# A change to a kernel

A Trainium2 kernel in Tile. Each change is traced through the code before it is run; then its result is given, and at the end why.

## The inputs

From the reference program:

~~~python
D_MODEL = 1024
BATCH = 1
SEQ = 512
DEPTH = 2
GRID_W = 64
CTX_LEN = 256
RET_HEADS = 4
RET_QK_DIM = 64
RET_V_DIM = 128
RET_CHUNK = 128
ATT_HEADS = 4
ATT_KV_HEADS = 2
ATT_HEAD_DIM = 128
ATT_BLOCK = 128
ROPE_THETA = 10000.0
POOL_WINDOWS = (2, 4, 8, 16)
POOL_GROUP_DIM = 128
N_BRANCH = 3
BRANCH_WIDTH = 512
FFN_DIM = 3584
N_EXPERTS = 8
TOP_K = 2
NORM_EPS = 1e-6
GN_EPS = 1e-5
RET_QK_WIDTH = RET_HEADS * RET_QK_DIM
RET_WIDTH = RET_HEADS * RET_V_DIM
ATT_Q_WIDTH = ATT_HEADS * ATT_HEAD_DIM
ATT_KV_WIDTH = ATT_KV_HEADS * ATT_HEAD_DIM
POOL_WIDTH = len(POOL_WINDOWS) * POOL_GROUP_DIM
IN_SPLITS = (RET_QK_WIDTH, RET_QK_WIDTH, RET_WIDTH, RET_WIDTH, ATT_Q_WIDTH, ATT_KV_WIDTH, ATT_KV_WIDTH, POOL_WIDTH, N_BRANCH * D_MODEL)
IN_WIDTH = sum(IN_SPLITS)
kernel_name = 'hybrid_retention_gqa_pool_moe_dit'
~~~

The reference program's inputs, by name, type and shape:

~~~text
x: float32 [1, 512, 1024]
c: float32 [1, 1024]
ctx: float32 [1, 256, 1024]
c_ctx: float32 [1024]
w_ada: float32 [2, 1024, 6144]
b_ada: float32 [2, 6144]
norm_mix: float32 [2, 1024]
norm_ffn: float32 [2, 1024]
w_in: float32 [2, 1024, 6144]
ret_decay: float32 [2, 2, 4]
ret_gn: float32 [2, 512]
attn_qn: float32 [2, 128]
attn_kn: float32 [2, 128]
pool_w: float32 [2, 4, 128, 128]
pool_scale: float32 [2, 512]
w_branch: float32 [2, 3, 512, 1024]
w_out: float32 [2, 1024, 1024]
ffn_w1: float32 [1, 1024, 3584]
ffn_w3: float32 [1, 1024, 3584]
ffn_w2: float32 [1, 3584, 1024]
moe_router: float32 [1, 1024, 8]
moe_router_b: float32 [1, 8]
moe_w1: float32 [1, 8, 1024, 3584]
moe_w3: float32 [1, 8, 1024, 3584]
moe_w2: float32 [1, 8, 3584, 1024]
final_norm: float32 [1024]
~~~

## The kernel

This version passes the check below. Parts that the changes do not touch are left out, as marked.

~~~python
import math
from contextlib import ExitStack
import numpy as np
import concourse.bass as bass
import concourse.tile as tile
from concourse import mybir
from concourse.bass import ds
from concourse._compat import with_exitstack
F32 = mybir.dt.float32
F32R = mybir.dt.float32r
BF = mybir.dt.bfloat16
I32 = mybir.dt.int32
U32 = mybir.dt.uint32
AF = mybir.ActivationFunctionType
OP = mybir.AluOpType
AX = mybir.AxisListType
PSUM = bass.MemoryType.PSUM
DRAM = bass.MemoryType.DRAM
D = 1024
L = 512
C = 256
T0 = L + C
KT = D // 128
F = 3584
FT = F // 128
NE = 8
EPS = 1e-6
# ... lines 28 to 31 left out
class Stream:
    def __init__(self, tc, raws, raw_bufs):
        self.nc, self.raws, self.raw_bufs = tc.nc, raws, raw_bufs
        self.items, self.halves, self.tiles = [], [], {}
# ... lines 36 to 38 left out
    def add(self, src, views):
# ... lines 40 to 58 left out
                t = self.raws[self.n_dma % len(self.raws)].tile([128, 2048], F32, name="raw")
# ... lines 60 to 72 left out
            hi = self.pool.tile([128, 1024], F32R, name="wh")
            lo = self.pool.tile([128, 1024], F32R, name="wl")
# ... lines 75 to 89 left out
def tile_backbone(
# ... lines 91 to 94 left out
    moe_w1, moe_w3, moe_w2, final_norm, tab, out, dbg=None,
):
    nc = tc.nc
    V, A, PE, G, SY = nc.vector, nc.scalar, nc.tensor, nc.gpsimd, nc.sync
    consts = ctx.enter_context(tc.tile_pool(name="consts", bufs=1, reuse_waits="tile"))
    rawp = ctx.enter_context(tc.tile_pool(name="rawp", bufs=2, reuse_waits="tile"))
    small = ctx.enter_context(tc.tile_pool(name="small", bufs=2, reuse_waits="tile"))
    vp = ctx.enter_context(tc.tile_pool(name="vecs", bufs=1, reuse_waits="tile"))
    dram = ctx.enter_context(tc.tile_pool(name="dram", bufs=1, space=DRAM, reuse_waits="tile"))
    def dump(name, ap):
        if dbg is not None and name in dbg:
# ... lines 106 to 113 left out
    def ada_sum(li, j, nv):
        acc = {}
        def use(h):
            def fn(raw):
                if h == 0:
                    acc["t"] = st["adap"].tile([128, 2, 512], F32, name="acc")
# ... lines 120 to 147 left out
    lcp = lc0.enter_context(tc.tile_pool(name="lcp", bufs=1, reuse_waits="tile"))
    diff = lcp.tile([128, 896], F32, name="diff")
    G.iota(diff, pattern=[[1, 896]], base=-384, channel_multiplier=-1, allow_small_or_imprecise_dtypes=True)
    V.tensor_scalar(ident, diff[:, 384:512], 0.0, None, op0=OP.is_equal)
    idp1 = lcp.tile([128, 128], F32, name="idp1")
    V.tensor_scalar(idp1, ident, 1.0, None, op0=OP.add)
# ... lines 154 to 158 left out
    def rsqrt(out_ap, v, n, make=None):
        def tl(nm, dt):
            return make() if make else small.tile([128, n], dt, name=f"rs_{nm}{n}")
        s = tl("s", I32).bitcast(I32)
        V.tensor_scalar(s, v.bitcast(I32), 1, None, op0=OP.logical_shift_right)
        s2 = s if make else tl("t", I32)
        V.tensor_scalar(s2, s, -1, magic, op0=OP.mult, op1=OP.add)
        vh = v if make else tl("v", F32)
        V.tensor_scalar(vh, v, -0.5, None, op0=OP.mult)
        r = s2.bitcast(F32)
        if make:
            a = make()
        for it in range(3):
            if not make:
                a = tl("a", F32)
            V.tensor_mul(a, r, r)
            V.tensor_mul(a, a, vh)
            r1 = out_ap if it == 2 else r if make else tl("r", F32)
            V.scalar_tensor_tensor(r1, a, 1.5, r, op0=OP.add, op1=OP.mult)
            r = r1
    def split(hi, lo, src):
        A.activation(hi, src, AF.Copy)
        V.tensor_sub(lo, src, hi)
# ... lines 182 to 207 left out
    g2b = vp.tile([128, D], F32, name="g2b")
# ... lines 209 to 230 left out
    def ada_sum_unit(li, j, nv):
        def fn(hs):
            acc = hs[1]
# ... lines 234 to 245 left out
    class Mixer:
# ... lines 247 to 361 left out
        def retention(self):
            li, T, mt = self.li, self.T, st["mt"]
            for pr in range(2):
# ... lines 365 to 382 left out
                for h in (2 * pr, 2 * pr + 1):
# ... lines 384 to 416 left out
                    prev = None
                    def scores(kts, q0, q1):
# ... lines 419 to 425 left out
                        for j, kt in enumerate(kts):
# ... lines 427 to 436 left out
                            got.append((sh, sl))
                        return got
                    def values(po, kts, s, n, first, last):
                        for j, kt in enumerate(kts):
                            sh, sl = s[j]
                            PE.matmul(po[:, :n], vh[:, kt], sh[:, :n], start=first and j == 0, stop=False)
                            PE.matmul(po[:, :n], vh[:, kt], sl[:, :n], start=False, stop=False)
                            PE.matmul(po[:, :n], vl[:, kt], sh[:, :n], start=False, stop=last and j == len(kts) - 1)
                    pairs = [(0, 1), (2, 3), (4, 5)]
                    for i, kts in enumerate(pairs):
                        if prev:
                            values(o, pairs[i - 1], prev, L, i == 1, False)
                        prev = scores(kts, 0, L)
                        yield
                    values(o, pairs[2], prev, L, False, True)
                    oT = mt([128, T], F32, "f3")
                    sq = mt([128, T], F32, "f3")
                    A.activation(oT[:, :L], o, AF.Copy)
                    A.activation(sq[:, :L], o, AF.Square)
                    if li == 0:
# ... lines 457 to 460 left out
                        A.activation(oT[:, L:], p[:, 0, :C], AF.Copy)
                        A.activation(sq[:, L:], p[:, 0, :C], AF.Square)
# ... lines 463 to 470 left out
                    V.scalar_tensor_tensor(y[:, :T], oT[:, :T], gnh[li][:, h:h + 1], self.raw.pop(f"rg{h}"), op0=OP.mult, op1=OP.mult)
                    G.dma_start(st["ysp", li][0][h], y[:, :T])
                    yield
            load_y(li, self, 0)
        def attention(self):
            li, T, mt = self.li, self.T, st["mt"]
            kT, vt = {}, {}
            for kv in range(2):
                yield from self.wait(f"sak{kv}", f"av{kv}")
                p = self.to_tokens(self.raw.pop(f"av{kv}"), 6)
                vh = mt([128, 6, 128], F32R, "avh")
                vl = mt([128, 6, 128], F32R, "avl")
                split(vh, vl, p)
# ... lines 484 to 486 left out
                t = self.raw.pop(f"ak{kv}")
# ... lines 488 to 490 left out
                self.rope(t, st["rope_a"], lambda s, x, hi=hi, lo=lo: split(hi[:, s], lo[:, s], x), True)
                kT[kv] = (hi, lo)
                yield
                for h in (2 * kv, 2 * kv + 1):
# ... lines 495 to 498 left out
                    self.rope(self.raw.pop(f"aq{h}"), st["rope_a"], lambda s, x: split(qh[:, s], ql[:, s], x), li == 0)
                    y = mt([128, T], F32, "yt")
                    yield
                    def probs(t):
# ... lines 503 to 506 left out
                        ts = slice(128 * t, 128 * t + 128)
                        for j in range(n // w):
                            ks = slice(k0 + j * w, k0 + j * w + w)
# ... lines 510 to 519 left out
                        A.activation(P[:, :n].rearrange("p (a b) -> p a b", b=w), pv, AF.Exp, bias=nb, scale=rs[:, t:t + 1], accum_out=sm)
# ... lines 521 to 524 left out
                    def turn(pn, ph, pl, j):
                        P, n = pn
                        p = self.to_tokens(P, n)
                        for i in range(n // 2):
                            split(ph[i][:, :, 128 * j:128 * j + 128], pl[i][:, :, 128 * j:128 * j + 128], p[:, 2 * i:2 * i + 2])
                    def weigh(ph, pl, t0):
                        kts = range(6) if t0 < 4 else range(4, 6)
                        p = st["s2"].tile([128, 2, 512], F32, name="s2")
                        for i, kt in enumerate(kts):
                            o = p[:, 0, :256]
                            PE.matmul(o, vt[kv][0][:, kt], ph[i // 2][:, i % 2], start=(i == 0), stop=False)
                            PE.matmul(o, vt[kv][0][:, kt], pl[i // 2][:, i % 2], start=False, stop=False)
                            PE.matmul(o, vt[kv][1][:, kt], ph[i // 2][:, i % 2], start=False, stop=(i == len(kts) - 1))
                        A.activation(y[:, 128 * t0:128 * t0 + 256], p[:, 0, :256], AF.Copy)
                    todo = [t for t in self.tiles]
                    prev, pend = None, None
                    for t in todo:
                        if pend:
                            weigh(*pend)
                            pend = None
                        if prev is not None:
                            if (t - 1) % 2 == 0:
                                pt = [[mt([128, 2, 256], F32R, n) for _ in range(3)] for n in ("pth", "ptl")]
                            turn(prev, *pt, (t - 1) % 2)
                            if (t - 1) % 2:
                                pend = (*pt, t - 2)
                        prev = probs(t)
                        yield
                    turn(prev, *pt, 1)
                    yield
                    weigh(*pt, todo[-1] - 1)
                    G.dma_start(st["ysp", li][1][h], y[:, :T])
                    yield
        def pooling(self):
            li, T, mt = self.li, self.T, st["mt"]
            for g, w in enumerate(WINS):
                yield from self.wait(f"u{g}")
                u = self.raw.pop(f"u{g}")
                if g == 0:
                    pw = mt([128, 4, 128], F32, "pw")
                    SY.dma_start(pw, pool_w[li].rearrange("g c d -> c g d"))
                    pwh = mt([128, 4, 128], F32R, "pwh")
                    pwl = mt([128, 4, 128], F32R, "pwl")
                    split(pwh, pwl, pw)
# ... lines 569 to 589 left out
                split(dh[:, :T], dl[:, :T], d[:, :T])
# ... lines 591 to 593 left out
                for j, (c0, c1) in enumerate(self.chunks):
# ... lines 595 to 598 left out
                    A.activation(y[:, c0:c1], o, AF.Copy, scale=vec[li][:, R_PS + g:R_PS + g + 1])
                G.dma_start(st["ysp", li][2][g], y[:, :T])
# ... lines 601 to 603 left out
    def load_y(li, m, b):
        st["yr"] = st["my"].tile([128, 4, m.T], F32, name="yr")
        G.dma_start(st["yr"], st["ysp", li][b].rearrange("h p t -> p h t"))
    def merge_units(li, m):
# ... lines 608 to 610 left out
        for b in range(3):
            for mq in range(2):
                ws.add(w_branch[li, b].rearrange("(k p) m -> p k m", p=128)[:, :, 512 * mq:512 * mq + 512], V_BR)
                for hf in range(2):
                    def fn(hs, b=b, mq=mq, hf=hf):
                        (wh, wl), = hs
                        mg = st["mg"]
                        if mq == 0 and hf == 0:
                            st["yh"] = [mg.tile([128, T], F32R, name="yh", bufs=5) for _ in range(4)]
                            st["yl"] = [mg.tile([128, T], F32R, name="yl", bufs=5) for _ in range(4)]
                            for k in range(4):
                                split(st["yh"][k], st["yl"][k], st["yr"][:, k])
# ... lines 623 to 625 left out
                        for q in range(2):
                            mt = 4 * mq + 2 * hf + q
                            gt = mg.tile([128, T], F32, name="gt", bufs=3)
                            SY.dma_start(gt, st["gsp", li][8 * b + mt])
                            for c0, c1 in chunks:
                                p = st["mm"].tile([128, 512], F32, name="mm")
                                pv = p[:, :c1 - c0]
                                for k in range(4):
                                    w0 = slice(128 * q, 128 * q + 128)
                                    PE.matmul(pv, wh[:, k, w0], yh[k][:, c0:c1], start=(k == 0), stop=False)
                                    PE.matmul(pv, wh[:, k, w0], yl[k][:, c0:c1], start=False, stop=False)
                                    PE.matmul(pv, wl[:, k, w0], yh[k][:, c0:c1], start=False, stop=(k == 3))
                                mixed = st["mixed"]
                                if b == 0:
                                    V.scalar_tensor_tensor(mixed[:, mt, c0:c1], gt[:, c0:c1], 1.0, pv, op0=OP.add, op1=OP.mult)
                                else:
                                    V.scalar_tensor_tensor(gt[:, c0:c1], gt[:, c0:c1], 1.0, pv, op0=OP.add, op1=OP.mult)
                                    (G if b == 1 else V).tensor_add(mixed[:, mt, c0:c1], mixed[:, mt, c0:c1], gt[:, c0:c1])
                            if b == 2:
                                A.activation(st["hh"][:, mt, :T], mixed[:, mt, :T], AF.Copy, scale=0.5)
                                V.scalar_tensor_tensor(st["hl"][:, mt, :T], mixed[:, mt, :T], 0.5, st["hh"][:, mt, :T], op0=OP.mult, op1=OP.subtract)
                    unit(ph, 1, fn)
    def out_units(li, m):
# ... lines 649 to 651 left out
        def part(mt, i):
            c0, c1, s = parts[i]
            wh, wl = kept[mt]
            p = st["mm"].tile([128, 512], F32, name="mm")
            pv = p[:, :c1 - c0]
            for k in range(KT):
                PE.matmul(pv, wh[:, k], st["hh"][:, k, c0:c1], start=(k == 0), stop=False)
                PE.matmul(pv, wh[:, k], st["hl"][:, k, c0:c1], start=False, stop=False)
                PE.matmul(pv, wl[:, k], st["hh"][:, k, c0:c1], start=False, stop=(k == KT - 1))
            xt = xv(mt, c0, c1)
            V.scalar_tensor_tensor(xt, pv, mod[li][:, s, 16 + mt:17 + mt], xt, op0=OP.mult, op1=OP.add)
# ... lines 663 to 678 left out
    def square_in(mt, c0, c1):
        if mt == 0:
            if c0 == 0:
                st["ssq"] = st["nrm"].tile([128, T0], F32, name="ssq")
            A.activation(st["ssq"][:, c0:c1], xv(0, c0, c1), AF.Square)
        else:
            q = st["nrm"].tile([128, L], F32, name="nt", bufs=3)[:, :c1 - c0]
            A.activation(q, xv(mt, c0, c1), AF.Square)
            V.tensor_add(st["ssq"][:, c0:c1], st["ssq"][:, c0:c1], q)
    def norm_part(s, wait=1, wait2=1):
# ... lines 689 to 692 left out
        later.extend([nothing] * wait + [lambda: got.append(norm_stat())] + [nothing] * wait2 + [lambda: norm_lat(got[0])])
    def norm_stat():
# ... lines 695 to 699 left out
        V.tensor_scalar(v, p[:, :n], 1.0 / D, EPS, op0=OP.mult, op1=OP.add)
        r = small.tile([128, n], F32, name=f"nr{n}")
        rsqrt(r, v, n)
        return r
    def norm_lat(r):
# ... lines 705 to 708 left out
        A.activation(rb, p, AF.Copy)
# ... lines 710 to 712 left out
    def norm_ctx():
# ... lines 714 to 716 left out
        V.tensor_scalar(v, p[:, :C], 1.0 / D, EPS, op0=OP.mult, op1=OP.add)
        r = st["ssq"][:, L:T0]
        rsqrt(r, v, C, wide)
        norm_scale(1, L, T0, r)
    def norm_scale(s, c0, c1, p):
        for k in range(KT):
            t = st["nrm"].tile([128, L], F32, name="nt", bufs=3)[:, :c1 - c0]
            hh, hl = st["hh"][:, k, c0:c1], st["hl"][:, k, c0:c1]
            E = G if s == 0 and k in (3, 6) else V
            E.tensor_mul(t, xv(k, c0, c1), p[:, :c1 - c0])
            sc, sh = AB[:, s, 0, k:k + 1], AB[:, s, 1, k:k + 1]
            A.activation(hh, t, AF.Identity, bias=sh, scale=sc)
            if k % 2 and E is V:
                V.tensor_scalar(t, t, sc, sh, op0=OP.mult, op1=OP.add)
            else:
                A.activation(t, t, AF.Identity, bias=sh, scale=sc)
            E.tensor_sub(hl, t, hh)
    GF = 4
    def ffn_units():
        def up(f, hs):
            (ah, al), (bh, bl) = hs
            fp = st["fp"]
            gh = fp.tile([128, T0], F32R, name="gh", bufs=GF + 2)
            gl = fp.tile([128, T0], F32R, name="gl", bufs=GF + 2)
            st["g", f] = (gh, gl)
            for c0, c1 in ((0, L), (L, T0)):
                ps = []
                for wh, wl in ((ah, al), (bh, bl)):
                    p = st["mm"].tile([128, 512], F32, name="mm")
                    pv = p[:, :c1 - c0]
                    for k in range(KT):
                        PE.matmul(pv, wh[:, k], st["hh"][:, k, c0:c1], start=(k == 0), stop=False)
                        PE.matmul(pv, wh[:, k], st["hl"][:, k, c0:c1], start=False, stop=False)
                        PE.matmul(pv, wl[:, k], st["hh"][:, k, c0:c1], start=False, stop=(k == KT - 1))
                    ps.append(pv)
# ... lines 752 to 756 left out
                split(gh[:, c0:c1], gl[:, c0:c1], sv)
        def down(g, hs):
            last = g == FT // GF - 1
            parts = [(0, 0, L), (1, L, T0)]
            jobs = [(mt, p) for p in parts for mt in range(KT)] if last else [(mt, p) for mt in range(KT) for p in parts]
            for mt, (s, c0, c1) in jobs:
                p = st["mm"].tile([128, 512], F32, name="mm")
                pv = p[:, :c1 - c0]
                for j in range(GF):
                    wh, wl = hs[j]
                    gh, gl = st["g", GF * g + j]
                    w0 = slice(128 * mt, 128 * mt + 128)
                    PE.matmul(pv, wh[:, 0, w0], gh[:, c0:c1], start=(j == 0), stop=False)
                    PE.matmul(pv, wh[:, 0, w0], gl[:, c0:c1], start=False, stop=False)
                    PE.matmul(pv, wl[:, 0, w0], gh[:, c0:c1], start=False, stop=(j == GF - 1))
                xt = xv(mt, c0, c1)
                V.scalar_tensor_tensor(xt, pv, mod[0][:, s, 40 + mt:41 + mt], xt, op0=OP.mult, op1=OP.add)
                if last:
# ... lines 775 to 780 left out
        def add_down(g):
            for j in range(GF // 2):
                r0 = (GF * g + 2 * j) * 128
                ws.add(ffn_w2[0, r0:r0 + 256].rearrange("(k p) m -> p k m", p=128), V_ROW)
# ... lines 785 to 797 left out
    order = ["u0 u2 rq0 rk0 rv0 rg0 g0 g2 g4 ada4 rv2 rg2 g6 ada5 g8 ada6 ak0 av0 aq0 g10 ada7 g12 ada8 g14 aq2 "
# ... lines 799 to 801 left out
    def plan_layer(li):
        m = mixers[li]
        for nm in order[li].split():
# ... lines 805 to 823 left out
    def add_w2(e, ch):
        for h in range(2):
            r0 = 512 * ch + 256 * h
            ws.add(moe_w2[0, e, r0:r0 + 256].rearrange("(k p) m -> p k m", p=128), V_ROW)
    todo = [(e, ch) for e in range(NE) for ch in range(NCH)]
    for i, (e, ch) in enumerate(todo):
        for w in (moe_w1, moe_w3):
            v = w[0, e].rearrange("(k p) m -> p k m", p=128)
            for h in range(2):
                ws.add(v[:, 4 * h:4 * h + 4, 512 * ch:512 * ch + 512], V_K4)
# ... lines 834 to 837 left out
    def run(ph, gen=None):
# ... lines 839 to 846 left out
        if gen is not None:
            for _ in gen:
                pass
    st["xsp"] = dram.tile([128, KT, T0], F32, name="xsp0")
    st["hS"] = dram.tile([L, D], F32, name="hS")
    st["acc"] = dram.tile([L + 128, D], F32, name="acc")
    st["lg"] = vp.tile([128, 4, NE], F32, name="lg")
    for li in range(2):
        T = T0 if li == 0 else L
        st["gsp", li] = [dram.tile([128, T], F32, name=f"gsp{li}_{j}") for j in range(24)]
        st["ysp", li] = [dram.tile([4, 128, T], F32, name=f"ysp{li}_{b}") for b in range(3)]
# ... lines 858 to 863 left out
    hpool = hp0.enter_context(tc.tile_pool(name="hpool", bufs=1, reuse_waits="tile"))
# ... lines 865 to 867 left out
    wpool = wp0.enter_context(tc.tile_pool(name="wpool", bufs=4, reuse_waits="tile"))
    st["wpool"] = wpool
    st["adap"] = wp0.enter_context(tc.tile_pool(name="adap", bufs=2, reuse_waits="tile"))
    ws.stage(wpool, 3, limits["mix0"])
    with tc.tile_pool(name="start", bufs=1, reuse_waits="tile") as sp, tc.tile_pool(name="start_ps", bufs=8, space=PSUM, reuse_waits="tile") as mm:
        st["mm"], st["sp"] = mm, sp
        st["accr"] = lambda t: (lambda r: [r[:, :512], r[:, 512:]])(sp.tile([128, D], F32, name="junk"))
        xtok = sp.tile([128, 6, D], F32, name="xtok")
# ... lines 876 to 879 left out
        def load_x(t):
            SY.dma_start(xtok[:, t], x[0, 128 * t:128 * t + 128] if t < 4 else ctxt[0, 128 * t - L:128 * t - L + 128])
        def load_ada(j, h):
            r = rawp.tile([128, 2048], F32, name="raw") if (j, h) == (3, 0) else sp.tile([128, 2048], F32, name="araw", bufs=3)
            SY.dma_start(r.rearrange("p (k m) -> p k m", k=4), ada_src(0, j, h))
# ... lines 885 to 894 left out
        A.dma_start(rdb, bass.AP(tensor=ret_decay.tensor, offset=ret_decay.offset, ap=[[0, 128], [1, 16]]))
# ... lines 896 to 898 left out
        A.activation(th, p[:, :16], AF.Tanh, scale=0.5)
        V.scalar_tensor_tensor(scol, th, 1.0, p[:, :16], op0=OP.add, op1=OP.mult)
        V.tensor_scalar(scol, scol, 0.5, None, op0=OP.mult)
        ss = sp.tile([128, 6], F32, name="ss")
        xT = sp.tile([128, KT, T0], F32, name="xT0")
        def turn(t):
            junk = sp.tile([128, D], F32, name="junk")
            A.activation(junk, xtok[:, t], AF.Square, accum_out=ss[:, t:t + 1])
            for h in range(2):
# ... lines 908 to 914 left out
                else:
                    A.activation(dst, pv, AF.Copy)
# ... lines 917 to 928 left out
        V.tensor_scalar(vv, ss, 1.0 / D, EPS, op0=OP.mult, op1=OP.add)
        rr = sp.tile([128, 6], F32, name="rr")
        rsqrt(rr, vv, 6)
# ... lines 932 to 936 left out
        def spread_rr():
            for t0, t1 in ((0, 4), (4, 6)):
# ... lines 939 to 941 left out
                rb.append(p[:, :128 * (t1 - t0)])
# ... lines 943 to 949 left out
        SY.dma_start(st["xsp"], xT)
        SY.dma_start(rope_t, tab[:, :2048].rearrange("p (a b) -> p a b", a=4))
        A.dma_start(ptab, tab[:, 2048:2112].rearrange("p (a b c) -> p a b c", a=4, b=2))
        A.dma_start(g2b, bass.AP(tensor=b_ada.tensor, offset=b_ada[1, 5 * D:6 * D].offset, ap=[[0, 128], [1, D]]))
        A.activation(lg2, rdb, AF.Exp)
        V.tensor_scalar(lgc, lg2, -1.0, None, op0=OP.mult)
        def norm0(k):
            for s, (c0, c1) in enumerate(((0, L), (L, T0))):
                sc, sh = AB[:, s, 0, k:k + 1], AB[:, s, 1, k:k + 1]
                A.activation(st["hh"][:, k, c0:c1], u[:, k, c0:c1], AF.Identity, bias=sh, scale=sc)
                if k % 4 == 3:
                    A.activation(u[:, k, c0:c1], u[:, k, c0:c1], AF.Identity, bias=sh, scale=sc)
                else:
                    V.tensor_scalar(u[:, k, c0:c1], u[:, k, c0:c1], sc, sh, op0=OP.mult, op1=OP.add)
# ... lines 964 to 970 left out
    def router_setup():
# ... lines 972 to 975 left out
        A.dma_start(rbt, bass.AP(tensor=moe_router_b.tensor, offset=moe_router_b.offset, ap=[[0, 128], [1, NE]]))
        modulation(1, 1, R_NFFN)
        st["abrow"] = []
        for w in range(2):
# ... lines 980 to 982 left out
            r = nrm.tile([128, D], F32, name=f"abrow{w}")
            A.activation(r.rearrange("p (a b) -> p a b", a=2), p, AF.Copy)
            st["abrow"].append(r)
# ... lines 986 to 993 left out
        G.iota(jp, pattern=[[1, 128]], base=0, channel_multiplier=-1, allow_small_or_imprecise_dtypes=True)
        V.tensor_scalar(upper, jp, 0.0, None, op0=OP.is_gt)
        V.memset(onesb, 1.0)
        G.iota(e8, pattern=[[1, NE]], base=0, channel_multiplier=0, allow_small_or_imprecise_dtypes=True)
        G.iota(slot, pattern=[[1, SL]], base=1, channel_multiplier=0, allow_small_or_imprecise_dtypes=True)
        G.iota(tp[:, 0:1], pattern=[[1, 1]], base=0, channel_multiplier=1, allow_small_or_imprecise_dtypes=True)
        V.tensor_scalar(tp[:, 1:2], tp[:, 0:1], float(L), None, op0=OP.add)
# ... lines 1001 to 1005 left out
        zero = nrm.tile([128, D], F32, name="rowx", bufs=2)
        V.memset(zero, 0.0)
        A.dma_start(st["acc"][L:], zero)
    CAP, OVF = 128, 64
    SL = CAP + OVF
# ... lines 1011 to 1013 left out
    slot = vp.tile([128, SL], F32, name="slot")
# ... lines 1015 to 1018 left out
    def router_half(i):
# ... lines 1020 to 1025 left out
        for j in range(2):
# ... lines 1027 to 1030 left out
            junk = nrm.tile([128, D], F32, name="rowh", bufs=2)
            A.activation(junk.rearrange("p (a b) -> p a b", a=2), p, AF.Square, accum_out=ss[:, j:j + 1])
            for k in range(KT):
                PE.matmul(lp[:, NE * t:NE * t + NE], xv(k, 128 * t, 128 * t + 128), st["rw"][:, k], start=(k == 0), stop=(k == KT - 1))
            ps.append(p)
        v = small.tile([128, 2], F32, name="rvar")
        V.tensor_scalar(v, ss, 1.0 / D, EPS, op0=OP.mult, op1=OP.add)
        r = small.tile([128, 2], F32, name="rrs")
        rsqrt(r, v, 2)
        hs = [nrm.tile([128, D], F32, name="rowh", bufs=2) for _ in range(2)]
        for j in range(2):
            V.tensor_mul(hs[j], ps[j].rearrange("p a b -> p (a b)"), st["abrow"][0])
        for j in range(2):
            t = 2 * i + j
            V.scalar_tensor_tensor(lg[:, t], lp[:, NE * t:NE * t + NE], r[:, j:j + 1], st["rb"], op0=OP.mult, op1=OP.add)
            V.max(top[:, t], lg[:, t])
            V.max_index(idx[:, t], top[:, t], lg[:, t])
        for j in range(2):
            t = 2 * i + j
            V.scalar_tensor_tensor(hs[j], hs[j], r[:, j:j + 1], st["abrow"][1], op0=OP.mult, op1=OP.add)
            SY.dma_start(st["hS"][128 * t:128 * t + 128], hs[j])
            x_ = nrm.tile([128, D], F32, name="rowx", bufs=2)
            A.activation(x_.rearrange("p (a b) -> p a b", a=2), ps[j], AF.Copy)
            SY.dma_start(st["acc"][128 * t:128 * t + 128], x_)
    def moe():
        es = ExitStack()
        mo = es.enter_context(tc.tile_pool(name="mo", bufs=1, reuse_waits="tile"))
        ew = ExitStack()
        rawp2 = ew.enter_context(tc.tile_pool(name="rawp2", bufs=4, reuse_waits="tile"))
        wm = ew.enter_context(tc.tile_pool(name="wm", bufs=13, reuse_waits="tile"))
        pa = es.enter_context(tc.tile_pool(name="pa", bufs=1, space=PSUM, reuse_waits="tile"))
        ws.raws, ws.raw_bufs = [rawp2, rawp2, rawp, rawp, rawp2, rawp2], 6
        ws.stage(wm, 5, limits["moe"])
        ws.on_pool = range(ws.n_split, ws.n_split + 6, 2)
        def bank(tag):
            return pa.tile([128, 512], F32, name=tag)
        def banks(tag):
            return pa.tile([128, 2, 512], F32, name=tag)
        hS, acc, lg = st["hS"], st["acc"], st["lg"]
# ... lines 1070 to 1072 left out
        for j in range(2):
            V.tensor_tensor(sel[:, j], idf[:, :, j:j + 1].to_broadcast([128, 4, NE]), e8[:, None, :].to_broadcast([128, 4, NE]), op=OP.is_equal)
        selb = mo.tile([128, 4, NE], BF, name="selb")
        V.tensor_add(selb, sel[:, 0], sel[:, 1])
        rp = bank("tr")
# ... lines 1078 to 1085 left out
        V.scalar_tensor_tensor(pos, rp[:, :4 * NE].rearrange("p (t e) -> p t e", e=NE), 1.0, selb, op0=OP.add, op1=OP.mult)
# ... lines 1087 to 1094 left out
        def weights():
            wt = mo.tile([128, 4, 2], F32, name="wt")
            ex = mo.tile([128, 4], F32, name="ex")
            V.tensor_sub(ex, top[:, :, 1], top[:, :, 0])
            A.activation(ex, ex, AF.Exp)
            V.tensor_scalar(wt[:, :, 0], ex, 1.0, None, op0=OP.add)
            V.reciprocal(wt[:, :, 0], wt[:, :, 0])
            V.tensor_mul(wt[:, :, 1], ex, wt[:, :, 0])
# ... lines 1103 to 1112 left out
        mx = ew.enter_context(tc.tile_pool(name="moex", bufs=1, side="right", reuse_waits="tile"))
        def slots_a(posv, slotv, n):
            oh = mx.tile([128, 4, SL], BF, name="oh")
            for t in range(4):
                V.tensor_scalar(oh[:, t, :n], slotv[:, :n], posv(t), None, op0=OP.is_equal)
            return oh
        def slots_b(oh, n, rows, wv=None):
            p = bank("tr")
# ... lines 1121 to 1129 left out
            for i, (s0, s1) in enumerate(parts):
                m = s1 - s0
                c = mx.tile([128, 8], F32, name=f"slc{i}", bufs=2)
                w = 2 if wv is None else 6
                V.tensor_copy(c[:m, :w], p[:m, 6 * i:6 * i + w])
                got.append(c)
            for i, (s0, s1) in enumerate(parts):
                m = s1 - s0
                ii = mx.tile([128, 2], I32, name=f"sli{i}", bufs=2)
                V.tensor_copy(ii[:m, 0:1], got[i][:m, 0:1])
                res.append((m, ii))
            rows.extend(gather(res))
            for (m, ii), c in zip(res, got):
                V.tensor_scalar(c[:m, 6:7], c[:m, 1:2], -1.0, 1.0, op0=OP.mult, op1=OP.add)
                V.scalar_tensor_tensor(ii[:m, 1:2], tp[:m, 1:2], c[:m, 6:7], c[:m, 0:1], op0=OP.mult, op1=OP.add)
# ... lines 1145 to 1149 left out
        def take_weights(cs, c, parts):
            got = []
            for i, (s0, s1) in enumerate(parts):
                m = s1 - s0
                w = mx.tile([128, 2], F32, name=f"slw{i}", bufs=2)
                V.tensor_add(w[:m, 0:1], cs[i][:m, c:c + 1], cs[i][:m, c + 1:c + 2])
                V.tensor_add(w[:m, 1:2], w[:m, 0:1], cs[i][:m, c + 2:c + 3])
                got.append(w[:, 1:2])
            return got
        def gather(res):
            out_ = []
            for i, (m, ii) in enumerate(res):
                g = mx.tile([128, D], F32, name=f"gat{i}", tag=("gat", "yo")[i], bufs=1)
                G.indirect_dma_start(out=g[:m], out_offset=None, in_=hS,
                                     in_offset=bass.IndirectOffsetOnAxis(ap=ii[:m, 0:1], axis=0))
                out_.append(g)
            return out_
        def turn_rows(g, m, hi, lo, qs=None):
            w = 4 if m == 128 else 8
            for q in range(KT // w) if qs is None else qs:
                p = bank("tr")
                pv = p[:, :w * m].rearrange("p (k m) -> p k m", k=w)
                for k in range(w):
                    kk = w * q + k
                    PE.transpose(pv[:, k], g[:m, 128 * kk:128 * kk + 128], ident[:m, :m])
                split(hi[:, w * q:w * q + w], lo[:, w * q:w * q + w], pv)
        def scatter(y, m, ii):
            G.indirect_dma_start(out=acc, out_offset=bass.IndirectOffsetOnAxis(ap=ii[:m, 1:2], axis=0),
                                 in_=y[:m], in_offset=None, compute_op=OP.add)
        def up3(p, W, xh, xl):
            for k in range(KT):
                wh, wl = W[k // 2][0][:, k % 2], W[k // 2][1][:, k % 2]
                PE.matmul(p, xh[:, k], wh, start=(k == 0), stop=False)
                PE.matmul(p, xl[:, k], wh, start=False, stop=False)
                PE.matmul(p, xh[:, k], wl, start=False, stop=(k == KT - 1))
        def turn_g(g, n, hi, lo):
            p = bank("tr")
            pv = p[:, :4 * n].rearrange("p (k m) -> p k m", k=4)
# ... lines 1188 to 1201 stand in the diff
            def prep(self, i):
                e = self.e
                if i == 0:
                    self.oh = slots_a(lambda t: pos[:, t, e:e + 1], slot, SL)
                elif i == 1:
                    self.rows = []
                    if e:
                        self.slots, self.w = slots_b(self.oh, SL, self.rows, lambda t: wts[:, t, e])
                    else:
                        self.slots = slots_b(self.oh, SL, self.rows)
                elif i == 2:
                    self.xh = mx.tile([128, KT, 128], F32R, name="xh", bufs=2)
                    self.xl = mx.tile([128, KT, 128], F32R, name="xl", bufs=2)
                    turn_rows(self.rows[0], 128, self.xh, self.xl, [0])
                elif i == 3:
                    turn_rows(self.rows[0], 128, self.xh, self.xl, [1])
                else:
                    if e == 0:
                        p, parts = bank("tr"), [(0, 128), (128, SL)]
                        weigh_slots(p, 0, 4, self.oh, lambda t: wts[:, t, e], parts)
                        cs = [mx.tile([128, 8], F32, name=f"slc{i}", bufs=2) for i in range(2)]
                        for i, (s0, s1) in enumerate(parts):
                            V.tensor_copy(cs[i][:s1 - s0, :4], p[:s1 - s0, 4 * i:4 * i + 4])
                        self.w = take_weights(cs, 0, parts)
                    self.xo = mx.tile([128, KT, 128], F32R, name="xo", bufs=1)
                    turn_rows(self.rows[1], OVF, self.xo[:, :, :OVF], self.xo[:, :, OVF:])
        experts = [Expert(e) for e in range(NE)]
        halved = {}
        def fold(p, n):
            t = mx.tile([OVF, 512], F32, name="fold", bufs=1)
            A.activation(t[:, :n], p[OVF:, :n], AF.Copy)
            V.tensor_add(t[:, :n], t[:, :n], p[:OVF, :n])
            return t
        def up2(W, xo, tag):
            p = bank(tag)
            n = 0
            for k in range(KT):
                for w in W[k // 2]:
                    PE.matmul(p, xo[:, k], w[:, k % 2], start=(n == 0), stop=(n == 2 * KT - 1))
                    n += 1
            return p
        def down2(y2, W, go, first, last):
            for j in range(4):
                for n in range(2):
# ... lines 1246 to 1253 stand in the diff
            weigh(yo, ex.y.rearrange("p a b -> p (a b)"), f)
            scatter(yo, 128, ii)
        def finish2(ex):
            (m, ii), f = ex.slots[1], ex.w[1]
            yo = mx.tile([OVF, D], F32, name="yo", tag="yo", bufs=1)
            for n in range(2):
                t = fold(ex.y2[:, n], 512)
                s = slice(512 * n, 512 * n + 512)
                V.scalar_tensor_tensor(yo[:, s], t, f[:m], g2b[:m, s], op0=OP.mult, op1=OP.mult)
            scatter(yo, m, ii)
        for i in range(5):
            experts[0].prep(i)
            if i == 1:
                weights()
                ws.pump()
            if i == 4:
                ws.ahead = 13
                ws.pump()
                ws.ahead = 5
        def turn_ovf(g2):
            go = mx.tile([128, 4, 128], F32R, name="go", tag="go", bufs=1)
            turn_g(g2, OVF, go[:, :, :OVF], go[:, :, OVF:])
            return go
        prev = None
        es.enter_context(tc.manual_schedule())
        def down_ovf(W2, go):
            ex, ch = prev[:2]
            if ch == 0:
                ex.y2 = banks("y2")
            down2(ex.y2, W2, go, ch == 0, ch == NCH - 1)
            if ch == NCH - 1:
                finish2(ex)
        def down_prev(W2, gh, gl):
            ex, ch = prev[:2]
            if ch == 0:
                ex.y = banks("y")
            down3(ex.y, W2, gh, gl, ch == 0, ch == NCH - 1)
            if ch == NCH - 1:
                finish(ex)
        def turn_prev():
            gh = mx.tile([128, 4, 128], F32R, name="gth", bufs=1)
            gl = mx.tile([128, 4, 128], F32R, name="gtl", bufs=1)
            turn_g(prev[2], 128, gh, gl)
            return gh, gl
        def last_ovf(W2):
            with tc.If(prev[4] > CAP):
                down_ovf(W2, prev[3])
        for e in range(NE):
            ex = experts[e]
            nxt = experts[e + 1] if e + 1 < NE else None
            count = nc.values_load(cnti[0:1, e:e + 1], min_val=0, max_val=L)
            for ch in range(NCH):
# ... lines 1306 to 1309 left out
                a = bank("a")
                up3(a, W1, ex.xh, ex.xl)
                if prev:
                    gp = turn_prev()
                g = mx.tile([128, 512], F32, name="g", bufs=1)
# ... lines 1315 to 1317 left out
                b = bank("b")
                up3(b, W3, ex.xh, ex.xl)
                V.tensor_mul(g, g, b)
                if nxt and ch in (2, 4, 5):
                    nxt.prep({2: 1, 4: 2, 5: 3}[ch])
                g2 = mx.tile([OVF, 512], F32, name="g2", bufs=2)
                if prev:
                    W2 = ws.take(4)
                if ch == 0 and prev:
                    last_ovf(W2)
                with tc.If(count > CAP):
                    t = fold(up2(W1, ex.xo, "z"), 512)
                    A.activation(g2, t, AF.Silu)
                    if ch:
                        go = turn_ovf(prev[3])
                    t = fold(up2(W3, ex.xo, "a"), 512)
                    V.tensor_mul(g2, g2, t)
                    if ch:
                        down_ovf(W2, go)
                    if ch == NCH - 1:
                        g2 = turn_ovf(g2)
                if nxt is None and ch == NCH - 1:
                    ws.ahead = 2
                ws.pump()
                if prev:
                    down_prev(W2, *gp)
                ws.pump()
                prev = (ex, ch, g, g2, count)
                if nxt and ch == NCH - 1:
                    nxt.prep(4)
# ... lines 1348 to 1354 stand in the diff
                ce = nc.values_load(cnti[0:1, ds(ei, 1)], min_val=0, max_val=L)
                pe_t = mx.tile([128, 4], F32, name="pe_t")
                V.tensor_copy(pe_t, pos[:, :, ds(ei, 1)].rearrange("p t o -> p (t o)"))
                au_t = mx.tile([128, 4, 4], BF, name="au_t")
                V.tensor_copy(au_t, wts[:, :, ds(ei, 1), :].rearrange("p t o c -> p t (o c)"))
                for base in range(SL, L, 128):
                    with tc.If(ce > base):
                        sl2 = mx.tile([128, 128], F32, name="sl2")
                        V.tensor_scalar(sl2, slot[:, :128], float(base), None, op0=OP.add)
                        oh = slots_a(lambda t: pe_t[:, t:t + 1], sl2, 128)
                        rows = []
                        res, sw = slots_b(oh, 128, rows, lambda t: au_t[:, t])
# ... lines 1367 to 1373 stand in the diff
                                W = []
                                for h in range(4):
                                    r = rawp.tile([128, 2048], F32, name="raw")
                                    src = w[0, ds(ei, 1), 256 * h:256 * h + 256, 512 * ch:512 * ch + 512]
                                    SY.dma_start(r[:, :1024].rearrange("p (k m) -> p k m", k=2),
                                                 src.rearrange("o (k p) m -> p (o k) m", p=128))
                                    wh = wm.tile([128, 1024], F32R, name="wh")
                                    wl = wm.tile([128, 1024], F32R, name="wl")
                                    split(wh, wl, r[:, :1024])
                                    W.append((wh.rearrange("p (k m) -> p k m", k=2), wl.rearrange("p (k m) -> p k m", k=2)))
                                p = bank(tag)
                                up3(p, W, xh, xl)
                                ps.append(p)
                            g = mx.tile([128, 512], F32, name="g", bufs=1)
                            A.activation(g, ps[0], AF.Silu)
                            V.tensor_mul(g, g, ps[1])
                            gh = mx.tile([128, 4, 128], F32R, name="gth", bufs=1)
                            gl = mx.tile([128, 4, 128], F32R, name="gtl", bufs=1)
                            turn_g(g, 128, gh, gl)
                            W = []
                            for j in range(4):
                                r = rawp.tile([128, 2048], F32, name="raw")
                                src = moe_w2[0, ds(ei, 1), 512 * ch + 128 * j:512 * ch + 128 * j + 128]
                                SY.dma_start(r[:, :1024], src.rearrange("o p m -> p (o m)"))
                                wh = wm.tile([128, 1024], F32R, name="wh")
                                wl = wm.tile([128, 1024], F32R, name="wl")
                                split(wh, wl, r[:, :1024])
                                W.append((wh.rearrange("p (k m) -> p k m", k=1), wl.rearrange("p (k m) -> p k m", k=1)))
                            down3(y, W, gh, gl, ch == 0, ch == NCH - 1)
                        (m, ii), f = res[0], sw[0]
# ... lines 1404 to 1430 stand in the diff
        T = m.T
        with tc.tile_pool(name="mix_mm", bufs=3, space=PSUM, reuse_waits="tile") as mm, tc.tile_pool(name="mix_s2", bufs=2, space=PSUM) as s2, \
                tc.tile_pool(name="mix_po", bufs=1, space=PSUM, reuse_waits="tile") as po:
            st["mm"], st["s2"], st["po"] = mm, s2, po
            n3, n2 = (15, 8) if li == 0 else (8, 14)
            my = ExitStack()
            st["my"] = my.enter_context(tc.tile_pool(name="my", bufs=1, side="right", reuse_waits="tile"))
            with tc.tile_pool(name="mx", bufs=1, side="right", reuse_waits="tile") as mx:
                def mt(shape, dt, name):
                    by = 4 * int(np.prod(shape[1:]))
                    if by <= 64:
                        return small.tile(shape, dt, name=name, bufs=2)
                    if by <= 2048:
                        return mx.tile(shape, dt, name=name, tag="t2", bufs=n2)
                    n = by // 4
                    t = mx.tile([128, n], dt, name=name, tag="t3", bufs=n3, padded_shape=[128, 896])
                    return t if len(shape) == 2 else t.rearrange("p (a b) -> p a b", a=shape[1])
                st["mt"] = mt
                st["accr"] = lambda t: [t[:, 1]] if t is not None else [mt([128, 512], F32, "accr") for _ in range(2)]
                ws.stage(st["wpool"], 3, limits[f"mix{li}"])
                def seq():
                    yield from m.pooling()
                    yield from m.retention()
                    yield from m.attention()
                run(f"mix{li}", seq())
            with tc.tile_pool(name="mg", bufs=1, side="right", reuse_waits="tile") as mg:
                st["mg"] = mg
                st["mixed"] = mg.tile([128, KT, T], F32, name="mixed")
                ws.stage(st["wpool"], 3 + li, limits[f"merge{li}"] + 3 + li)
                run(f"merge{li}")
                for b in range(3):
                    dump(f"y{b}_{li}", st["ysp", li][b])
            my.close()
            if li == 0:
                st["xrc"] = xc = ExitStack()
                st["xc"] = xc.enter_context(tc.tile_pool(name="xc", bufs=1, side="right", reuse_waits="tile")).tile([128, KT, C], F32, name="xc")
                SY.dma_start(st["xc"], st["xsp"][:, :, L:])
                st["nrm"] = xc.enter_context(tc.tile_pool(name="nrm0", bufs=1, side="right", reuse_waits="tile"))
# ... lines 1469 to 1472 left out
            st["xl"] = xr.enter_context(tc.tile_pool(name=f"xl{li}", bufs=1, side="right", reuse_waits="tile")).tile([128, KT, L], F32, name="xl")
            SY.dma_start(st["xl"], st["xsp"][:, :, :L])
            if li:
                st["nrm"] = xr.enter_context(tc.tile_pool(name="nrm1", bufs=1, side="right", reuse_waits="tile"))
            with tc.tile_pool(name="wo", bufs=5 - li, side="right", reuse_waits="tile") as wo:
# ... lines 1478 to 1485 left out
    def open_left(*pools):
        es = ExitStack()
        return es, [es.enter_context(tc.tile_pool(name=n, bufs=b, reuse_waits="tile")) for n, b in pools]
# ... lines 1489 to 1493 left out
    st["accr"] = lambda t: [t[:, 1]] if t is not None else (lambda r: [r[:, 0], r[:, 1]])(st["adap"].tile([128, 2, 512], F32, name="acc"))
    with tc.tile_pool(name="ffn_mm", bufs=8, space=PSUM, reuse_waits="tile") as mm:
        st["mm"] = mm
        ws.stage(st["wpool"], 3, limits["mix1"])
        with tc.tile_pool(name="fp", bufs=1, side="right", reuse_waits="tile") as fp:
# ... lines 1499 to 1507 left out
        G.dma_start(st["xsp"], xv(slice(0, KT), 0, L))
# ... lines 1509 to 1519 left out
INS = ['x', 'c', 'ctx', 'c_ctx', 'w_ada', 'b_ada', 'norm_mix', 'norm_ffn', 'w_in', 'ret_decay', 'ret_gn', 'attn_qn',
       'attn_kn', 'pool_w', 'pool_scale', 'w_branch', 'w_out', 'ffn_w1', 'ffn_w3', 'ffn_w2', 'moe_router',
       'moe_router_b', 'moe_w1', 'moe_w3', 'moe_w2', 'final_norm']
# ... lines 1523 to 1544 left out
def kernel(**inputs):
# ... lines 1546 to 1549 left out
    for name in INS + ["tab"]:
        a = tables() if name == "tab" else np.ascontiguousarray(inputs[name])
        arrays[f"in_{name}_dram"] = a
        args.append(nc.dram_tensor(f"in_{name}_dram", a.shape, mybir.dt.from_np(a.dtype), kind="ExternalInput").ap())
    args.append(nc.dram_tensor("out_0_dram", (1, L, D), F32, kind="ExternalOutput").ap())
# ... lines 1555 to 1558 left out
~~~

## The check

Each version is built for the chip and then run in the instruction-level simulator with its race detector on. The run must end, and the outputs must be finite and agree with the reference within bounds. A version can fail by a data race, a semaphore race, a deadlock, NaN or inf, wrong values, a read of memory that it has not written, or a refusal by the build. The simulator fills memory that was never written with NaN and refuses most reads of bytes that still belong to an earlier tile. Tile gives a tile its slot at its first write; tiles of one tag take their slots in the order in which the code first writes them, while other ready work may be reordered; a deadlock over slots is found when the kernel is built.

## Change 1, to the kernel above

~~~diff
--- before.py
+++ after.py
@@ -1188,14 +1188,13 @@
             for j in range(4):
                 PE.transpose(pv[:, j], g[:n, 128 * j:128 * j + 128], ident[:n, :n])
             split(hi, lo, pv)
-        def down3(y, W, gh, gl, first, last):
-            for j in range(4):
+        def down3(y, W, gh, gl, first, last, order=None):
+            for j, n in order or [(j, n) for j in range(4) for n in range(2)]:
                 wh, wl = W[j]
-                for n in range(2):
-                    s = slice(512 * n, 512 * n + 512)
-                    PE.matmul(y[:, n], gh[:, j], wh[:, 0, s], start=first and j == 0, stop=False)
-                    PE.matmul(y[:, n], gl[:, j], wh[:, 0, s], start=False, stop=False)
-                    PE.matmul(y[:, n], gh[:, j], wl[:, 0, s], start=False, stop=last and j == 3)
+                s = slice(512 * n, 512 * n + 512)
+                PE.matmul(y[:, n], gh[:, j], wh[:, 0, s], start=first and j == 0, stop=False)
+                PE.matmul(y[:, n], gl[:, j], wh[:, 0, s], start=False, stop=False)
+                PE.matmul(y[:, n], gh[:, j], wl[:, 0, s], start=False, stop=last and j == 3)
         class Expert:
             def __init__(self, e):
                 self.e = e
@@ -1246,8 +1245,8 @@
                     for i, w in enumerate(W[j]):
                         PE.matmul(y2[:, n], go[:, j], w[:, 0, 512 * n:512 * n + 512], start=first and j == 0 and i == 0,
                                   stop=last and j == 3 and i == 1)
-        def weigh(yo, y, f):
-            V.scalar_tensor_tensor(yo, y, f, g2b, op0=OP.mult, op1=OP.mult)
+        def weigh(yo, y, f, s=slice(0, D)):
+            V.scalar_tensor_tensor(yo, y, f, g2b[:, s], op0=OP.mult, op1=OP.mult)
         def finish(ex):
             (m, ii), f = ex.slots[0], ex.w[0]
             yo = mx.tile([128, D], F32, name="yo", tag="yo", bufs=1)
@@ -1348,7 +1347,16 @@
         gp = turn_prev()
         W2 = ws.take(4)
         last_ovf(W2)
-        down_prev(W2, *gp)
+        ex = prev[0]
+        tf = mx.tile([128, 8], F32, name="tfin", bufs=1)
+        fw = tf[:, 5:6]
+        V.tensor_copy(tf[:, 4:5], ex.slots[0][1][:, 0:1])
+        V.tensor_copy(fw, ex.w[0])
+        to = mx.tile([128, KT, 128], F32R, name="xo", bufs=1)
+        for t in range(4):
+            V.tensor_scalar(tf[:, t:t + 1], tf[:, 4:5], float(1 - 128 * t), None, op0=OP.add)
+            V.tensor_scalar(to[:, t], slot[:, :128], tf[:, t:t + 1], None, op0=OP.is_equal)
+        down3(ex.y, W2, *gp, False, True, [(j, n) for n in range(2) for j in range(4)])
         most = nc.values_load(cnti[0:1, NE:NE + 1], min_val=0, max_val=L)
         with tc.If(most > SL):
             with tc.For_i(0, NE, 1) as ei:
@@ -1367,7 +1375,7 @@
                         xh = mx.tile([128, KT, 128], F32R, name="xh", bufs=2)
                         xl = mx.tile([128, KT, 128], F32R, name="xl", bufs=2)
                         turn_rows(rows[0], 128, xh, xl)
-                        y = banks("y")
+                        y = banks("y2")
                         for ch in range(NCH):
                             ps = []
                             for w, tag in ((moe_w1, "a"), (moe_w3, "b")):
@@ -1404,27 +1412,43 @@
                         yo = mx.tile([128, D], F32, name="yo", tag="yo", bufs=1)
                         weigh(yo, y.rearrange("p a b -> p (a b)"), f)
                         scatter(yo, 128, ii)
+        xs = []
+        for i in range(2):
+            xp = rawp2.tile([128, 2048], F32, name="raw")
+            for t in range(2):
+                xs.append(xp[:, D * t:D * t + D])
+                SY.dma_start(xs[-1], acc[256 * i + 128 * t:256 * i + 128 * t + 128])
+        fj = rawp2.tile([128, 2048], F32, name="raw")
+        fnb, junk = fj[:, :D], fj[:, D:]
+        A.dma_start(fnb, bass.AP(tensor=final_norm.tensor, offset=final_norm.offset, ap=[[0, 128], [1, D]]))
+        yhl = rawp2.tile([128, 2048], F32R, name="raw")
+        yo = mx.tile([128, D], F32, name="yo", tag="yo", bufs=1)
+        for n in range(2):
+            s = slice(512 * n, 512 * n + 512)
+            weigh(yo[:, s], ex.y[:, n], fw, s)
+            split(yhl[:, s], yhl[:, D + 512 * n:D + 512 * n + 512], yo[:, s])
+        y2, y = banks("y2"), banks("y")
+        os = [[y2[:, 0], y2[:, 1]], [bank("a"), bank("b")], [bank("z"), bank("tr")], [y[:, 0], y[:, 1]]]
+        ssf = mx.tile([128, 16], F32, name="ssf", bufs=1)
+        for n in range(2):
+            s = slice(512 * n, 512 * n + 512)
+            for t in range(4):
+                PE.matmul(os[t][n], to[:, t], yhl[:, s], start=True, stop=False)
+                PE.matmul(os[t][n], to[:, t], yhl[:, D + 512 * n:D + 512 * n + 512], start=False, stop=True)
+            for t in range(4):
+                V.tensor_add(xs[t][:, s], xs[t][:, s], os[t][n])
+                A.activation(junk[:, s], xs[t][:, s], AF.Square, accum_out=ssf[:, 4 * n + t:4 * n + t + 1])
+        V.tensor_mul(xs[0], xs[0], fnb)
+        V.tensor_add(ssf[:, 8:12], ssf[:, 0:4], ssf[:, 4:8])
+        V.tensor_scalar(ssf[:, 8:12], ssf[:, 8:12], 1.0 / D, EPS, op0=OP.mult, op1=OP.add)
+        rf = ssf[:, 12:16]
+        rsqrt(rf, ssf[:, 8:12], 4)
+        A.activation(xs[0], xs[0], AF.Copy, scale=rf[:, 0:1])
+        for t in range(1, 4):
+            V.scalar_tensor_tensor(xs[t], xs[t], rf[:, t:t + 1], fnb, op0=OP.mult, op1=OP.mult)
+        for t in (1, 0, 2, 3):
+            SY.dma_start(out[0, 128 * t:128 * t + 128], xs[t])
         ew.close()
-        fin = es.enter_context(tc.tile_pool(name="fin", bufs=1, side="right", reuse_waits="tile"))
-        fnb = fin.tile([128, D], F32, name="fnb")
-        A.dma_start(fnb, bass.AP(tensor=final_norm.tensor, offset=final_norm.offset, ap=[[0, 128], [1, D]]))
-        ssf = fin.tile([128, 4], F32, name="ssf")
-        vf = fin.tile([128, 4], F32, name="vf")
-        rf = fin.tile([128, 4], F32, name="rf")
-        xs = [fin.tile([128, D], F32, name="xt", bufs=4) for _ in range(4)]
-        for t in range(4):
-            SY.dma_start(xs[t], acc[128 * t:128 * t + 128])
-        xf = [fin.tile([128, D], F32, name="xf", bufs=4) for _ in range(4)]
-        for h in (slice(0, 2), slice(2, 4)):
-            for t in range(h.start, h.stop):
-                junk = fin.tile([128, D], F32, name="fj", bufs=2)
-                A.activation(junk, xs[t], AF.Square, accum_out=ssf[:, t:t + 1])
-                (G if t else V).tensor_mul(xf[t], xs[t], fnb)
-            V.tensor_scalar(vf[:, h], ssf[:, h], 1.0 / D, EPS, op0=OP.mult, op1=OP.add)
-            rsqrt(rf[:, h], vf[:, h], 2)
-            for t in range(h.start, h.stop):
-                V.tensor_scalar(xf[t], xf[t], rf[:, t:t + 1], None, op0=OP.mult)
-                SY.dma_start(out[0, 128 * t:128 * t + 128], xf[t])
         es.close()
     def mix_phase(li):
         m = mixers[li]
~~~

### Trace

1. Hunks in order.
 - `down3` gains `order`; the default list gives the old (j, n) nesting. Touches the `y` PSUM pair.
 - `weigh` gains a column slice `s` on `g2b`.
 - The tail: `down_prev(W2, *gp)` becomes copies into `tfin`, four one-hot blocks `to` in tag "xo", and a `down3` with n outermost. The last `finish` (weigh and scatter) goes.
 - The rare-overflow loop takes `banks("y2")` instead of `banks("y")`.
 - The final part: pool `fin` goes; four `rawp2` tiles (`xs` pairs, `fj`, `yhl`), a `yo`, eight PSUM banks, `ssf` and `rsqrt(…, 4)` come, before `ew.close()`.

2. `down3` by hand. Default order is (0,0),(0,1),(1,0)…(3,1), as before. The tail's order is (0,0),(1,0),(2,0),(3,0),(0,1)…(3,1). `first` is False, so no start flag; the last chunk must accumulate. Were the banks opened? `prev` is (expert 7, NCH-1, …), and chunk 0 of expert 7 went through `down_prev` with `ch == 0` in the trip ch = 1, giving start at j = 0 for each n. The two n halves are 512 fp32 each, one 2 KiB bank each, so neither start clears the other's bits. Stop falls at j = 3 for both n. The flags are right.

3. One-hot arithmetic. `slot` comes from `iota(base=1)`: column c holds c+1. `tf[:, t]` is token + 1 − 128t. Equality means c = token − 128t. For token 300: t = 2 gives 45, column 44, and 256 + 44 = 300; t = 1 gives 173, outside 1..128; t = 3 gives −83. Exactly one block matches. The matmul contracts over slots p with `to[:, t]` as stationary, so the output row is the token in block t. As the Trainium skill's TensorE page states, the product is lhsT.T @ rhs, which fits.

4. What of an unused slot? The formula `ii[:m, 1:2] = tp[:, 1]·(1 − c1) + c0` sends it to a spare row, while column 0 keeps c0. The new code uses column 0. The filling lines of `p` are left out, but the gather already takes column 0 as a row of `hS`, and expert 7's weight comes from the one-hot sums in `slots_b`. With an empty one-hot column the token sum and weight are both 0, so the added row is y·0 into token 0. The y values come from a gathered, finite row. No harm follows.

5. Lifetimes across the overflow loop. `slots_b` in the loop makes new `sli0` and `slw0` tiles, bufs 2. `tf[:, 4:5]` and `fw` are copied before it, and nothing after reads `ex.slots` or `ex.w`. `tfin` is its own tag. `to` holds the only "xo" slot until the end; does the loop ask for "xo"? Its printed lines use xh, xl, gth, gtl, g, gat, yo, sl2, pe_t, au_t, oh and others, and the lines that are in the diff context show no "xo". Expert 7's `xo` was last read in `up2` of its last chunk, before `to`'s first write, so the slot is free.

6. `ex.y` now stays live over the loop, in tag "y", bufs 1. A `banks("y")` there would wait for ever on a release that comes later; the changed line `y = banks("y2")` removes that. The earlier y2 user is `ex.y2`, last read by `finish2` inside `last_ovf(W2)`, ahead of the loop.

7. Final PSUM. Tags tr, a, b, z are one bank each, y and y2 two: 8 banks. `os` uses all eight once each. The new `y` is first written at t = 3, n = 0. Both `weigh(yo[:, s], ex.y[:, n], fw, s)` stand earlier, so `ex.y` is released first and no cycle arises. Every group has its own bank with start then stop. VectorE reads bank (t,0) while TensorE may write (t,1): for t = 0 that is y2 bank 0 against bank 1, no shared bank.

8. `rawp2` tag "raw", bufs 4: xp0, xp1, fj, yhl fill exactly four slots of 8 KiB. Does the stream still hold some? Its raws are read by splits; the last `ws.take(4)` and its `down3` precede, so their readers come before in order. No fifth tile is asked for. The loop's raw tiles are `rawp`. `wm` demand is unchanged.

9. Who writes before reading? `xs` halves by DMA from `acc`; these depend on all scatters and on `router_half`'s writes, through Tile's tracking of the DRAM tile. `fnb` by `A.dma_start`; `junk` is output only. `yhl`: n = 0 writes 0..511 and 1024..1535, n = 1 writes 512..1023 and 1536..2047; each matmul reads those same ranges. `to[:, 0:4]` is written, 4..7 never read. `ssf` columns 0..3 and 4..7 by accum_out, 8..11 and 12..15 later. All are covered.

10. Operands. `weigh` takes one PSUM tensor (`ex.y`), SBUF `g2b` and SBUF scalar `fw`: the skill's PSUM page allows one PSUM tensor input for VectorE. `tensor_add(xs, xs, os)` likewise. Both matmul operands are F32R, written by converting ScalarE and VectorE ops into F32R tiles. N is 512, one bank. GpSimd touches no PSUM here. `Copy` with a pointer scale matches the engine's scale operand.

11. Norm values. Row 0: `xs[0]·fnb`, after both squares were taken from it, then × rf. Rows 1..3: `xs·rf·fnb`. Statistics are the sum of two halves, /D + EPS, `rsqrt` over four columns; inside, `vh` is a fresh tile, so `v` is not spoiled, and `rf` is written only at it == 2. The three-step formula is as before. Output order (1,0,2,3) covers four distinct row blocks.

12. Could the absent scatter of expert 7 be missed elsewhere? For its first 128 tokens the sum is added from `os`; its overflow 64 goes by `finish2`, and beyond 192 by the loop from base SL. No token is counted twice or lost.

13. Space. `tfin` 32 bytes, `ssf` 64, and up to five n = 4 tags in `small` at 2 × 32 bytes, 320: at most 416 bytes. The whole total cannot be formed since pool contents are left out.

14. Closing. `ew.close()` now follows the output DMAs, which are accessors of `xs`; Tile orders the release. Names `y`, `ex`, `os`, `s` are locals.

15. Weighing: no fault was found. The riskiest new access is `ex.y` living past the loop and then being replaced by a second "y" tile; it is closed by `y = banks("y2")` in the loop and by both `weigh` calls standing before the matmul into `os[3]`. What remains is a small space risk. The forecast is a pass.

Verdict before the run: it passes the check (chance of passing: 86 in 100).

### Result

The version passed the check. It also gave the right result on a Trainium2 chip.

## Why change 1 passed

A near version deadlocked:

~~~text
DeadlockException: Deadlock detected!
Tile sli0_31325 (needed by I-31271, BassTileConditionalBlock from kernel.py::1353) is waiting for a slot of tag 'sli0' (without tag= or offset=, a tile's tag is its name) of pool 'moex' (bufs=2); only 1 of that tag's slots is held (by sli0_28653), but this control-flow block can't start until as many are free as its body uses.
If the tiles on a line above must be live at the same time, raise bufs= for their tag or give some of them another tag.
  line 1578, in kernel: with tile.TileContext(nc) as tc:
~~~

From that version to this one:

~~~diff
--- before.py
+++ after.py
@@ -1349,4 +1349,12 @@
         last_ovf(W2)
         ex = prev[0]
+        tf = mx.tile([128, 8], F32, name="tfin", bufs=1)
+        fw = tf[:, 5:6]
+        V.tensor_copy(tf[:, 4:5], ex.slots[0][1][:, 0:1])
+        V.tensor_copy(fw, ex.w[0])
+        to = mx.tile([128, KT, 128], F32R, name="xo", bufs=1)
+        for t in range(4):
+            V.tensor_scalar(tf[:, t:t + 1], tf[:, 4:5], float(1 - 128 * t), None, op0=OP.add)
+            V.tensor_scalar(to[:, t], slot[:, :128], tf[:, t:t + 1], None, op0=OP.is_equal)
         down3(ex.y, W2, *gp, False, True, [(j, n) for n in range(2) for j in range(4)])
         most = nc.values_load(cnti[0:1, NE:NE + 1], min_val=0, max_val=L)
@@ -1415,15 +1423,8 @@
         A.dma_start(fnb, bass.AP(tensor=final_norm.tensor, offset=final_norm.offset, ap=[[0, 128], [1, D]]))
         yhl = rawp2.tile([128, 2048], F32R, name="raw")
-        (m, ii), f = ex.slots[0], ex.w[0]
-        tf = mx.tile([128, 8], F32, name="slc0", bufs=2)
-        V.tensor_copy(tf[:, 4:5], ii[:, 0:1])
-        to = mx.tile([128, KT, 128], F32R, name="xo", bufs=1)
-        for t in range(4):
-            V.tensor_scalar(tf[:, t:t + 1], tf[:, 4:5], float(1 - 128 * t), None, op0=OP.add)
-            V.tensor_scalar(to[:, t], slot[:, :128], tf[:, t:t + 1], None, op0=OP.is_equal)
         yo = mx.tile([128, D], F32, name="yo", tag="yo", bufs=1)
         for n in range(2):
             s = slice(512 * n, 512 * n + 512)
-            weigh(yo[:, s], ex.y[:, n], f, s)
+            weigh(yo[:, s], ex.y[:, n], fw, s)
             split(yhl[:, s], yhl[:, D + 512 * n:D + 512 * n + 512], yo[:, s])
         y2, y = banks("y2"), banks("y")
~~~

The change keeps expert 7's result in `ex.y` past `with tc.If(most > SL):` and folds it in afterwards. The risk is anything of that expert held across the block. The passing version first copies the token column and the weight: `V.tensor_copy(tf[:, 4:5], ex.slots[0][1][:, 0:1])` and `V.tensor_copy(fw, ex.w[0])`, then builds `to`. So the tiles behind `ex.slots[0]` and `ex.w[0]` have their last reads before the block, and their slots can be released.

The near version read `(m, ii), f = ex.slots[0], ex.w[0]` after the block. The message says sli0_28653 held one of the two `sli0` slots while the conditional block needed `sli0_31325`. `slots_b` makes one `sli0` per call and the loop calls it for bases 192, 320 and 448, so the body likely needs both slots. The deciding rule comes from the message: the block cannot start until as many slots are free as its body uses. The later read could not run before the block, so neither moved.

`tfin` is a separate tag, and no printed line of the block uses "tfin" or "xo". `ex.y` also stays live; `y = banks("y2")` keeps the block off its single slot. The old kernel was safe because `finish(ex)` read everything before the block.

The trace in hindsight. The forecast was right. Step 5 decided it: "`tf[:, 4:5]` and `fw` are copied before it, and nothing after reads `ex.slots` or `ex.w`". It noted bufs 2 for `sli0` but did not state that a control-flow block needs all its slots free at once, and step 15 ranked `ex.y` as the riskier access instead. Step 4 on empty slots, and step 5's search for "xo", leaned on left-out lines of `slots_b`; the build and the pass settle the "xo" doubt and step 13's open space total. The pass does not show whether any run entered the overflow block.

To carry over. When a read of a rotating tile moves from before a Tile `If` or loop to after it, count the slots of that tag the block's body uses; if the held tile leaves too few, copy the needed values to a tag the body does not use first.
